# A change to a kernel

A Trainium2 kernel in raw Bass. Each change is traced through the code before it is run; then its result is given, and at the end why.

## The inputs

From the reference program:

~~~python
D_MODEL = 1024
BATCH = 1
SEQ = 1024
DEPTH = 1
CHUNK = 64
Q_BLOCK = 128
PLE_DIM = 256
D_FF = 4 * D_MODEL
EPS = 1e-6
GLA_HEADS = 4
GLA_DK = D_MODEL // 16
GLA_DV = D_MODEL // 8
GLA_GATE_RANK = 16
GLA_TAU = 16.0
GLA_WIDTH = GLA_HEADS * GLA_DV
MLA_HEADS = 8
MLA_NOPE = 64
MLA_ROPE = 32
MLA_V = 64
MLA_QK = MLA_NOPE + MLA_ROPE
MLA_Q_RANK = 256
MLA_KV_RANK = 128
MLA_WIDTH = MLA_HEADS * MLA_V
ROPE_THETA = 10000.0
D_MIX = GLA_WIDTH + MLA_WIDTH
IN_SPLITS = (GLA_HEADS * GLA_DK, GLA_HEADS * GLA_DK, GLA_WIDTH, GLA_GATE_RANK,
             GLA_WIDTH, MLA_Q_RANK, MLA_KV_RANK, MLA_ROPE)
D_IN = (GLA_HEADS * GLA_DK * 2 + GLA_WIDTH * 2 + GLA_GATE_RANK
        + MLA_Q_RANK + MLA_KV_RANK + MLA_ROPE)
POOL_WINDOWS = (2, 4, 8, 16)
N_POOL_GROUPS = len(POOL_WINDOWS)
POOL_WIDTH = D_MODEL // 2
POOL_GC = POOL_WIDTH // N_POOL_GROUPS
HEAD_DIM = 64
N_Q_HEADS = (D_MODEL // 2) // HEAD_DIM
N_KV_HEADS = 2
GROUP = N_Q_HEADS // N_KV_HEADS
WINDOW = 128
BLOCK = 128
def setup_inputs(seed=0):
    out = dict(first_inputs(seed))
    for name, value in second_inputs(seed + 1).items():
        if name != "x":
            out[name + "_2"] = value
    return out
def setup_inputs(seed=0):
    import zlib
    import numpy as np
    out = dict(_drawn_inputs(seed))
    spreads = {}
    factors = {'gla_gate_b': 2.89,
     'mla_q_norm': 6.879,
     'mla_kv_norm': 3.632,
     'qk_norm_q': 6.492,
     'qk_norm_k': 6.408,
     'ple_norm': 14.731,
     'b_ple_gate': 14.937,
     'b_in_2': 4.556,
     'attn_sinks_2': 8.0,
     'gla_gate_w2': 3.274,
     'gla_out_norm': 3.25}
    for name, (base, spread) in spreads.items():
        noise = np.random.default_rng([zlib.crc32(name.encode()), seed]).standard_normal(out[name].shape)
        drawn = base * np.exp(spread * noise) if base else spread * noise
        out[name] = __import__('jax').numpy.asarray(drawn.astype(out[name].dtype))
    for name, factor in factors.items():
        out[name] = (out[name] * factor).astype(out[name].dtype)
    return out
~~~

## The kernel

This version passes the check below. Parts that the changes do not touch are left out, as marked.

~~~python
import math
from contextlib import ExitStack
import concourse.bass as bass
import numpy as np
from concourse import mybir
F32 = mybir.dt.float32
F32R = mybir.dt.float32r
I32 = mybir.dt.int32
ACT = mybir.ActivationFunctionType
ALU = mybir.AluOpType
AX_X = mybir.AxisListType.X
P = 128
S = 1024
D = 1024
DT = D // P
HALF = 512
# ... lines 17 to 19 left out
GH, GDK, GDV, GRANK = 4, 64, 128, 16
NCH = S // CHUNK
MH, NOPE, ROPE, QKD = 8, 64, 32, 96
LEVELS = [32, 16, 8, 4, 2, 1]
PIECES = [(qt, c0, min((qt + 1) * P - c0, HALF)) for qt in range(WIN) for c0 in range(0, (qt + 1) * P, HALF)]
PIECES_T = [(half, kt, max(half * HALF, kt * P), (half + 1) * HALF - max(half * HALF, kt * P))
            for half in range(2) for kt in range(4 * half + 4)]
HD, NQ, NKV = 64, 8, 2
POOL_W = (2, 4, 8, 16)
NEG = -1e30
B_PP, B_WIN, B_WOUT, B_MLP1 = 0, 2, 18, 26
B_GATE, B_WIN2, B_MRG, B_WO2, B_MLP2, B_END = 90, 98, 108, 132, 140, 204
O_PP, O_WIN, O_WOUT, O_UP1, O_H1, O_GATE, O_WIN2, O_Y, O_WO2, O_UP2, O_H2 = (
    0, 2, 10, 18, 26, 58, 66, 74, 82, 90, 98)
C_ATTN, C_MLP, C_PLE, C_BPLE, C_MIXPRE, C_MIXPOST, C_MLPPRE, C_MLPPOST = range(0, 64, 8)
C_BIN, C_POOLS, C_GATEB, C_GOUT, C_QN, C_KVN, C_QKQ, C_QKK, C_SINK = 64, 90, 94, 96, 97, 99, 100, 101, 102
NCOL = 110
def build(nc, t):
    ctx = ExitStack()
    with ctx:
        base = (nc.sbuf_base + 31) // 32 * 32
        nc.bump_sbuf(int(207.75 * 1024) + base - nc.sbuf_base)
        def at(name, shape, kb, dt=F32):
            return nc.alloc_sbuf_tensor_at(name, shape, dt, offset=base + int(kb * 1024))
        def sem(name):
            return ctx.enter_context(nc.semaphore(name))
        XB, PB, QB_, WB, TB, RB, CB = 0, 32, 96, 160, 184, 192, 204
        X = at("X", [P, DT, S], XB)
        opP_hi, opP_lo = at("opP_hi", [P, DT, S], PB, F32R), at("opP_lo", [P, DT, S], PB + 32, F32R)
        opQ_hi, opQ_lo = at("opQ_hi", [P, DT, S], QB_, F32R), at("opQ_lo", [P, DT, S], QB_ + 32, F32R)
# ... lines 50 to 56 left out
        ident = at("ident", [P, P], CB + 0.5)
        col = at("col", [P, NCOL], CB + 1)
        small = at("small", [P, 64], CB + 1.5)
# ... lines 60 to 63 left out
        Z = at("Z", [P, 16, S], QB_)
        VT = at("VT", [P, WIN, 512], XB)
        Bc, E = at("Bc", [P, 2, S], XB + 16), at("E", [P, 2, S], XB + 24)
        KE = [at("KE0", [P, 2, S], TB), at("KE1", [P, 2, S], QB_ + 32)]
# ... lines 68 to 75 left out
        QX = at("QX", [P, 2, S], PB + 40)
        SQG = at("SQG", [P, 2, S], PB + 48)
        decay = small[:, 8:40]
        head_root = [KE[h // 2][:, h % 2, :] for h in range(GH)]
        head_gate = [E[:, 0, :], E[:, 1, :], Bc[:, 0, :], Bc[:, 1, :]]
        LSQ = at("LSQ", [P, 3, S], XB)
        LRT = at("LRT", [P, 2, S], XB + 16)
        QK = at("QK", [P, 2, 2, S], XB)
        SQ = at("SQ", [P, 2, S], XB + 16)
        SW = at("SW", [P, 2, S], XB + 24)
        RR = at("RR", [P, 2, S], PB)
        CT, SN = at("CT", [P, S], PB + 8), at("SN", [P, S], PB + 12)
        PT = at("PT", [P, 4, HALF], PB + 32)
        VA = at("VA", [P, 2, WIN, P], PB + 40)
# ... lines 90 to 105 stand in the diff
        O2 = at("O2", [P, 512], QB_ + 61)
        S2 = at("S2", [P, NQ, 256], QB_)
        P2 = at("P2", [P, NQ, 256], QB_ + 8)
        PT2 = at("PT2", [P, NQ, 2, P], QB_ + 40)
        kb2 = at("kb2", [P, 2, 256], QB_ + 48)
        mask2 = at("mask2", [P, 2, 256], QB_ + 50)
        qb2 = at("qb2", [P, 2, 4, P], RB + 8)
        wpool = at("wpool", [P, 4, P], RB + 4)
        icnt = at("icnt", [P, 4, 16], CB + 1.75)
        m8, e8, d8, r8 = (small[:, 48 + 0:56], small[:, 56:64], small[:, 8:16], small[:, 16:24])
        nm8 = small[:, 24:32]
        Xre = at("Xre", [P, DT, S], PB + 32)
        ps = ctx.enter_context(nc.psum_tensor("ps", [P, 8, HALF], F32))
        def banks(a, n):
            return ps[:, a:a + n, :].rearrange("p a b -> p (a b)")
# ... lines 121 to 123 left out
        operand_hi, operand_ready = sem("operand_hi"), sem("operand_ready")
        sq_done, ssq_done, stat_done, r_done = sem("sq_done"), sem("ssq_done"), sem("stat_done"), sem("r_done")
        x_landed = [sem(f"x_landed{k}") for k in range(DT)]
        x_back = [sem("x_back0"), sem("x_back1")]
        p_landed, cst_landed, ones_set = sem("p_landed"), sem("cst_landed"), sem("ones_set")
        pp_mm, pp_evac, pp_spilled = sem("pp_mm"), sem("pp_evac"), sem("pp_spilled")
        act_step, dve_step, pool_step = sem("act_step"), sem("dve_step"), sem("pool_step")
        relu_sq = sem("relu_sq")
        pp_back, gated, pp_used, x_upd = sem("pp_back"), sem("gated"), sem("pp_used"), sem("x_upd")
        y_stored = sem("y_stored")
        g = {n: sem("gla_" + n) for n in (
# ... lines 135 to 145 stand in the diff
        class Link:
            def __init__(self, eng, steps):
                self.eng, self.steps, self.n = eng, steps, 0
            def __call__(self, ins):
                ins.then_inc(self.steps, 1)
                self.n += 1
                self.eng.wait_ge(self.steps, self.n)
        def tile(ap, n):
            return ap[:, n, :] if isinstance(n, int) else ap[:, bass.ds(n, 1), :].rearrange("p a b -> p (a b)")
        def stream(eng, b0, n, body, n0=0):
            with eng.Fori(0, n // 2) as i:
                for j in range(2):
                    body(i * 2 + (b0 + j), i + b0 // 2, i * 2 + (n0 + j), j)
        block = ctx.enter_context(nc.Block())
        @block.sync
        def _(sp):
# ... lines 162 to 169 left out
            def head_weights(h, slot):
                if not isinstance(h, int) or h >= 2:
                    sp.wait_ge(m["job"], h * 12 - 20)
                sp.dma_start(wq_h[:, slot, :], t["w_uq"][bass.ds(h * P, P), :]).then_inc(m[f"w{slot}"], 16)
                sp.dma_start(wk_h[:, slot, :], t["w_uk"][bass.ds(h * P, P), :]).then_inc(m[f"w{slot}"], 16)
            def swap(h, slot):
                sp.wait_ge(m["nrm"], h * 2 + 2)
                if not isinstance(h, int) or h >= 1:
                    sp.wait_ge(m["rope"], h)
                sp.dma_start(SW[64:80, :, :], QK[80:96, slot, :, :]).then_inc(m["swap"], 16)
                sp.dma_start(SW[80:96, :, :], QK[64:80, slot, :, :]).then_inc(m["swap"], 16)
# ... lines 181 to 202 left out
        def _(pool):
            link = Link(pool, pool_step)
            pool.dma_start(col[:, :], t["cols"]).then_inc(cst_landed, 16)
            pool.dma_start(ident[:, :], t["ident"]).then_inc(cst_landed, 16)
            pool.dma_start(p_f[:, :, :], t["pT"].rearrange("(k p) n -> p k n", p=P)).then_inc(p_landed, 16)
            for k in range(DT):
# ... lines 209 to 216 left out
            pool.dma_start(gw2[0:GRANK, :], t["gw2"]).then_inc(g["w2"], 16)
            pool.dma_start(lmask[:, :, :], t["lmask"]).then_inc(g["consts"], 16)
            pool.dma_start(dmask[:, :], t["dmask"]).then_inc(g["consts"], 16)
            pool.wait_ge(stat_done, 1)
            link(pool.memset(reset[:, :], 1.0))
# ... lines 222 to 233 stand in the diff
            pool.wait_ge(m["consts"], 2)
            pool.memset(VA[:, 1, :, 0:64], 1.0).then_inc(m["consts"], 1)
            pool.wait_ge(m["consts"], 3)
# ... lines 237 to 243 stand in the diff
                    .then_inc(m["swn"], 1)
            pool.wait_ge(pp_spilled, 16)
            pool.wait_ge(operand_ready, O_H1 + 32)
            pool.dma_start(T[:, 1, :], t["pp_spill"][0:P, :]).then_inc(pp_back, 16)
            with pool.Fori(1, DT) as i:
# ... lines 249 to 251 left out
            pool.wait_ge(x_upd, DT)
            pool.dma_start(t["x_spill"].rearrange("(k p) n -> p k n", p=P), X[:, :, :]).then_inc(s["spill"], 16)
            pool.wait_ge(mm_done, B_WIN2)
            pool.dma_start(tabC[:, :], t["tabC"]).then_inc(s["consts"], 16)
            pool.dma_start(tabS[:, :], t["tabS"]).then_inc(s["consts"], 16)
# ... lines 257 to 275 stand in the diff
            for k in range(DT):
                pool.dma_start(Xre[:, k, :], t["x_spill"][k * P:(k + 1) * P, :]).then_inc(x_landed[k], 16)
            pool.wait_ge(s["mt"], DT)
            pool.dma_start(t["x_spill"].rearrange("(k p) n -> p k n", p=P), X[:, :, :]).then_inc(x2_spilled, 16)
            pool.wait_ge(x2_spilled, 16)
            pool.wait_ge(mm_done, B_MLP2 + 56)
            for k in range(DT):
                pool.dma_start(Xre[:, k, :], t["x_spill"][k * P:(k + 1) * P, :]).then_inc(x_landed[k], 16)
            for k in range(DT):
                pool.wait_ge(fin, k + 1)
                pool.dma_start(t["out"][k * P:(k + 1) * P, :], X[:, k, :]).then_inc(y_stored, 16)
            pool.wait_ge(y_stored, 16 * DT)
        @block.scalar
        def _(act):
            link = Link(act, act_step)
            def w_high(b, turn, slot):
# ... lines 292 to 294 left out
                act.activation(w_hi[:, slot, :], w_stage[:, slot, :], ACT.Copy).then_inc(w_hi_done, 1)
            def settle(done=ones_set, value=4):
                act.wait_ge(done, value)
# ... lines 298 to 301 left out
            def square(src, norm, n, waited=False):
                if not waited:
                    square_free(norm, n)
                act.activation(sqs[:, :], src, ACT.Square).then_inc(sq_done, 1)
            def one(ap, n):
                return ap[:, n:n + 1] if isinstance(n, int) else ap[:, bass.ds(n, 1)]
            def high(hi, src, cbase, n):
                settle()
                act.activation(tile(hi, n), src, ACT.Copy, scale=one(col, n + cbase)).then_inc(operand_hi, 1)
# ... lines 311 to 318 left out
            for k in range(2):
                act.activation(p_hi[:, k, :], p_f[:, k, :], ACT.Copy).then_inc(operand_hi, 1)
# ... lines 321 to 388 left out
            def evacuate(h, slot, j):
                bank, half = 6 + j % 2, slice(j % 2 * HALF, (j % 2 + 1) * HALF)
                act.wait_ge(m["job"], h * 12 + (j + 1))
                if j < 4:
                    rows = QKD if j < 2 else NOPE
# ... lines 394 to 413 left out
            def head(h, slot, more):
# ... lines 415 to 424 left out
            act.sem_inc(m["exp"], 2)
# ... lines 426 to 433 left out
            act.sem_inc(m["jev"], 2)
# ... lines 435 to 481 left out
            def gate_step(b, turn, n, slot):
# ... lines 483 to 485 left out
                act.activation(T[:, 0, :], T[:, 0, :], ACT.Sigmoid, bias=one(col, n + C_BPLE)).then_inc(gated, 1)
# ... lines 487 to 492 left out
            def win2_step(b, turn, n, slot):
                next_high(b, turn, slot)
                act.wait_ge(evac_done, b + 1)
                settle()
                act.activation(tile(Z2, n), tile(Z2, n), ACT.Identity, bias=one(col, n + C_BIN)).then_inc(s["z"], 1)
            stream(act, B_WIN2, 10, win2_step)
            act.wait_ge(s["spill"], 16)
            for gi in range(4):
                act.wait_ge(s["pmm"], gi + 1)
                act.activation(X[:, gi, :], banks(2 * (gi % 2), 2), ACT.Copy,
                               scale=col[:, C_POOLS + gi:C_POOLS + gi + 1]).then_inc(s["y"], 1)
            for w in range(2):
                act.wait_ge(s["vtr"], w + 1)
                act.activation(vpad[:, 1 + 4 * w:5 + 4 * w, :].rearrange("p a b -> p (a b)"), ps[:, 4 + w, :], ACT.Copy)\
                   .then_inc(s["vtc"], 1)
            act.wait_ge(s["rope"], 2)
            act.wait_ge(r_done, 4)
            def blocks_in(n, slot):
                if not isinstance(n, int) or n >= 2:
                    act.wait_ge(s["qk"], n - 1)
                cols = bass.ds(n * P, P)
# ... lines 514 to 561 stand in the diff
                    act.wait_ge(mm_done, B_WO2)
                act.activation(opQ_hi[:, k, :], X[:, k, :], ACT.Copy).then_inc(operand_hi, 1)
            def wo2_step(b, turn, n, slot):
                next_high(b, turn, slot)
                act.wait_ge(evac_done, b + 1)
                square(tile(X, n), 4, n)
            act.wait_ge(operand_ready, O_UP2)
            stream(act, B_WO2, 8, wo2_step)
            inverse_root(4, B_MLP2)
            for k in range(DT):
                act.wait_ge(s["mt"], k + 1)
                high(opP_hi, X[:, k, :], C_MLPPRE, k)
                square(X[:, k, :], 5, k)
            act.wait_ge(s["mt"], DT)
# ... lines 576 to 588 left out
        def _(v):
            link = Link(v, dve_step)
# ... lines 591 to 598 left out
            def low(hi, lo, src, count, n, cbase=None):
                v.wait_ge(operand_hi, n + (count + 1))
                h = tile(hi, n).bitcast(F32)
                if cbase is None:
                    ins = v.tensor_tensor(tile(lo, n), src, h, ALU.subtract)
                else:
                    ins = v.scalar_tensor_tensor(tile(lo, n), src, one(col, n + cbase), h, ALU.mult, ALU.subtract)
                ins.then_inc(operand_ready, 1)
# ... lines 607 to 637 left out
            v.tensor_tensor(LSQ[:, 0, :], LSQ[:, 0, :], LSQ[:, 1, :], ALU.add).then_inc(m["lat"], 1)
# ... lines 639 to 684 left out
            def states(pr):
                v.wait_ge(g["upd"], pr + 1)
                for c in range(NCH - 1):
# ... lines 688 to 690 left out
                    v.scalar_tensor_tensor(ST8[:, pr, c + 1, :], ST8[:, pr, c, :], decay[:, pr * NCH + c:pr * NCH + c + 1],
                                           u, ALU.mult, ALU.add).then_inc(g["states"], 1)
            def exponents(lv):
# ... lines 694 to 702 left out
                v.tensor_tensor(En[:, :, 1, :], Bn[:, :, 1, :], mid, ALU.subtract).then_inc(g["lexp"], 1)
                v.tensor_tensor(En[:, :, 0, :], mid, Bn[:, :, 0, :], ALU.subtract).then_inc(g["lexp"], 1)
            def factors(lv):
# ... lines 706 to 713 left out
                v.scalar_tensor_tensor(QE[lv % 2][:, :].rearrange("p (n l) -> p n l", l=size), qn[:, :, 1, :],
                                       GDK ** -0.5, En[:, :, 1, :], ALU.mult, ALU.mult).then_inc(g["lq"], 1)
                v.tensor_tensor(KE[lv % 2][:, :, :], k_t, E[:, :, :], ALU.mult).then_inc(g["lk"], 1)
# ... lines 717 to 734 left out
                    factors(lv + 1)
                merge(lv, 1)
                if lv == 0:
                    states(1)
            for h in range(GH):
# ... lines 740 to 753 stand in the diff
            link(v.tensor_scalar(kf[rows, :], ang[rows, :], 1.0 / (2 * math.pi), None, ALU.mult))
            link(v.tensor_copy(ki[rows, :], kf[rows, :]))
            link(v.tensor_copy(kf[rows, :], ki[rows, :]))
            c1 = 6.28125
            c2 = float(np.float32(np.round((2 * math.pi - c1) * 2 ** 20) / 2 ** 20))
            c3 = 2 * math.pi - c1 - c2
            for c in (c1, c2, c3):
# ... lines 761 to 769 stand in the diff
                    qk = QK[0:QKD, slot, a, :]
                    gain = col[0:QKD, C_QKQ + a:C_QKQ + a + 1]
                    v.scalar_tensor_tensor(qk, qk, gain, RR[0:QKD, a, :], ALU.mult, ALU.mult).then_inc(m["nrm"], 1)
            def rotate(h, slot):
# ... lines 774 to 779 stand in the diff
                v.tensor_tensor(qk, qk, SW[rows, :, :], ALU.add).then_inc(m["rope"], 1)
            def maximum(h, u):
                qt, c0, width = PIECES[u]
                sc = ps[:, u % 2, 0:width]
                v.wait_ge(m["scores"], h * 12 + (u + 1))
                if c0 + width == (qt + 1) * P:
                    v.memset(sc[0:64, width - 64:width], NEG).then_inc(m["corner"], 1)
                    v.wait_ge(m["corner"], h * 8 + (qt + 1))
                dst = mx8[:, qt:qt + 1] if c0 == 0 else mxb[:, qt - 4:qt - 3]
                v.tensor_reduce(dst, sc, AX_X, ALU.max).then_inc(m["red"], 1)
            def output(h, n, slot, half):
                o, sums = slice(64 * slot, 64 * slot + 64), slice(64 - 64 * slot, 128 - 64 * slot)
                v.wait_ge(m["pv"], h * 12 + (8 if half == 0 else 16))
                v.wait_ge(m["ofree"], h * 2 + (2 + half))
                v.reciprocal(T[o, half, 0:HALF], ps[sums, 4 + half, :]).then_inc(m["inv"], 1)
                v.wait_ge(m["inv"], h * 2 + (1 + half))
                dst = Z[o, 8 + n, half * HALF:(half + 1) * HALF] if isinstance(n, int) else \
                    Z[o, bass.ds(n + 8, 1), half * HALF:(half + 1) * HALF].rearrange("p a b -> p (a b)")
                v.tensor_tensor(dst, ps[o, 4 + half, :], T[o, half, 0:HALF], ALU.mult).then_inc(m["ofree"], 1)
            def head(h, n, n_before, slot, first, more):
                for u in range(12):
                    maximum(h, u)
                    if u == 3:
                        v.wait_ge(m["red"], h * 12 + 6)
                        v.sem_inc(m["mx"], 1)
# ... lines 805 to 807 left out
                v.tensor_tensor(mx8[:, 4:8], mx8[:, 4:8], mxb, ALU.max).then_inc(m["mx"], 1)
# ... lines 809 to 813 left out
            v.sem_inc(m["red"], 2)
            v.sem_inc(m["ofree"], 2)
            v.wait_ge(m["lat"], 4)
            normalise(0, 0)
            rotate(0, 0)
            for k in range(4):
                v.wait_ge(operand_hi, O_WOUT + k + 1)
                v.tensor_tensor(opP_lo[:, 4 + k, :], Z[:, 12 + k, :], opP_hi[:, 4 + k, :].bitcast(F32), ALU.subtract)\
                 .then_inc(operand_ready, 1)
# ... lines 823 to 875 left out
            def acc_down(b, turn, n, slot):
                next_low(b, turn, slot)
                v.wait_ge(mm_done, b + 1)
                v.tensor_tensor(tile(X, n), tile(X, n), banks(2 * slot, 2), ALU.add).then_inc(evac_done, 1)
            def first_down(b, turn, n, slot):
                next_low(b, turn, slot)
                v.wait_ge(mm_done, b + 1)
                v.tensor_copy(tile(X, n), banks(2 * slot, 2)).then_inc(evac_done, 1)
# ... lines 884 to 893 left out
            def gate_step(b, turn, n, slot):
                next_low(b, turn, slot)
                v.wait_ge(mm_done, b + 1)
                v.tensor_tensor(T[:, 0, :], banks(2 * slot, 2), R[:, :], ALU.mult).then_inc(evac_done, 1)
                v.wait_ge(gated, n + 1)
                v.wait_ge(pp_back, n * 16 + 16)
                v.tensor_tensor(T[:, 0, :], T[:, 0, :], T[:, 1, :], ALU.mult).then_inc(pp_used, 1)
                v.wait_ge(pp_used, n + 1)
                v.tensor_tensor(tile(X, n), tile(X, n), T[:, 0, :], ALU.add).then_inc(x_upd, 1)
                v.wait_ge(x_upd, n + 1)
                low(opP_hi, opP_lo, tile(X, n), O_WIN2, n, C_MIXPRE)
                add_square(3, n)
            stream(v, B_GATE, 8, gate_step)
            v.wait_ge(r_done, 4)
            v.wait_ge(mm_done, B_WIN2)
            def win2_step(b, turn, n, slot):
# ... lines 910 to 918 stand in the diff
                while step < width:
                    dst = T[:, slot, :]
                    v.tensor_copy(dst[:, 0:step], src[:, 0:step]).then_inc(dve_step, 1)
                    link.n += 1
                    link(v.tensor_tensor(dst[:, step:S], src[:, step:S], src[:, 0:S - step], ALU.add))
# ... lines 924 to 948 stand in the diff
                mk = mask2[:, 0 if first else 1, :]
                v.scalar_tensor_tensor(S2[:, :, :], banks(0, 4).rearrange("p (h k) -> p h k", k=256), HD ** -0.5,
                                       bc(mk.unsqueeze(1), [P, NQ, 256]), ALU.mult, ALU.add).then_inc(s["sc"], 1)
                v.wait_ge(s["sc"], n * 5 + 1)
                v.tensor_reduce(m8, S2[:, :, :], AX_X, ALU.max).then_inc(s["sc"], 1)
                v.wait_ge(s["sc"], n * 5 + 2)
                v.tensor_tensor(m8, m8, sink, ALU.max).then_inc(s["sc"], 1)
                v.wait_ge(s["sc"], n * 5 + 3)
# ... lines 957 to 986 stand in the diff
                    o = 3 * j + 2
                    b = i * 6 + (B_MRG + o)
                    next_low(b, None, o % 2)
                    v.wait_ge(mm_done, b + 1)
                    v.wait_ge(s["sig"], n * 2 + 2)
                    v.tensor_tensor(T[:, 0, :], T[:, 0, :], banks(4, 2), ALU.mult).then_inc(s["ptmp"], 1)
                    v.tensor_tensor(T[:, 1, :], T[:, 1, :], banks(6, 2), ALU.mult).then_inc(s["ptmp"], 1)
# ... lines 994 to 999 stand in the diff
            zero_squares(4)
            def wo2_step(b, turn, n, slot):
                next_low(b, turn, slot)
                v.wait_ge(mm_done, b + 1)
                v.tensor_copy(tile(X, n), banks(2 * slot, 2)).then_inc(evac_done, 1)
                add_square(4, n)
            stream(v, B_WO2, 8, wo2_step)
# ... lines 1007 to 1009 left out
            for k in range(DT):
                v.scalar_tensor_tensor(X[:, k, :], X[:, k, :], col[:, C_MIXPOST + k:C_MIXPOST + k + 1], R[:, :],
                                       ALU.mult, ALU.mult).then_inc(dve_step, 1)
                link.n += 1
                v.wait_ge(dve_step, link.n)
                v.wait_ge(x_landed[k], 32)
                v.tensor_tensor(X[:, k, :], X[:, k, :], Xre[:, k, :], ALU.add).then_inc(s["mt"], 1)
                v.wait_ge(s["mt"], k + 1)
                low(opP_hi, opP_lo, X[:, k, :], O_UP2, k, C_MLPPRE)
                add_square(5, k)
            def down2():
# ... lines 1021 to 1026 left out
                v.tensor_tensor(X[:, 7, :], X[:, 7, :], banks(2, 2), ALU.add).then_inc(evac_done, 1)
# ... lines 1028 to 1031 left out
            for k in range(DT):
# ... lines 1033 to 1035 left out
                v.tensor_tensor(X[:, k, :], X[:, k, :], Xre[:, k, :], ALU.add).then_inc(fin, 1)
        @block.tensor
        def _(pe):
            def product(psum, wslot, wcols, hi, lo, ks, ready=None, by_tile=False):
                for x, k in enumerate(ks):
                    if ready is not None:
                        pe.wait_ge(operand_ready, ready(k))
# ... lines 1043 to 1180 left out
            def job(g):
# ... lines 1182 to 1207 left out
            def scores_of(h, slot, u):
                qt, c0, width = PIECES[u]
# ... lines 1210 to 1221 left out
            def scores_t(h, slot, more, u):
                half, kt, q0, width = PIECES_T[u]
# ... lines 1224 to 1232 left out
            def values(h, slot, u):
                half, kt, q0, width = PIECES_T[u]
# ... lines 1235 to 1240 left out
            def head(h, slot, more):
# ... lines 1242 to 1256 left out
            pe.sem_inc(m["pv"], 4)
            for j in range(10):
                make(0, 0, j)
            pe.wait_ge(m["job"], 10)
            pe.sem_inc(m["job"], 2)
# ... lines 1262 to 1266 left out
            pe.wait_ge(m["exp"], 12 * MH + 2)
# ... lines 1268 to 1282 left out
            for gi in range(4):
                pe.wait_ge(s["pool"], gi + 1)
                if gi >= 2:
                    pe.wait_ge(s["y"], gi - 1)
# ... lines 1287 to 1289 left out
                mm.then_inc(s["pmm"], 1)
            pe.wait_ge(s["z"], 10)
            for w in range(2):
                for x in range(4):
                    mm = pe.transpose(ps[:, 4 + w, x * P:(x + 1) * P], Z2[:, 9, (4 * w + x) * P:(4 * w + x + 1) * P], ident[:, :])
                mm.then_inc(s["vtr"], 1)
            pe.wait_ge(s["vtc"], 2)
            pe.wait_ge(s["zero"], 2)
            pe.wait_ge(s["y"], 4)
            def scores2(n, slot):
                pe.wait_ge(s["blk"], n * 2 + 2)
                if not isinstance(n, int) or n >= 1:
                    pe.wait_ge(s["sc"], n * 5 - 4)
                for par in range(2):
                    for i in range(4):
                        h = 4 * par + i
# ... lines 1306 to 1327 stand in the diff
                        mm = pe.matmul(ps[:, 7, h * HD:(h + 1) * HD], PT2[:, h, kt, :],
# ... lines 1329 to 1347 stand in the diff
                        o = 3 * j + q
                        b = i * 6 + (B_MRG + o)
                        dense(opP_hi, opP_lo, None)(b, None, None, o % 2)
                    o = 3 * j + 2
                    b = i * 6 + (B_MRG + o)
                    pe.wait_ge(w_lo_done, b + 1)
                    pe.wait_ge(s["mrg"], i * 2 + (j + 1))
                    product(4, o % 2, wcols, opQ_hi, opQ_lo, range(4), lambda k: O_Y + k + 1)
                    product(6, o % 2, lambda x: wcols(x + 4), opQ_hi, opQ_lo, range(4, 8), lambda k: O_Y + k + 1)\
                        .then_inc(mm_done, 1)
            stream(pe, B_WO2, 8, dense(opQ_hi, opQ_lo, lambda k: O_WO2 + k + 1))
            statistic(4)
            mlp(B_MLP2, 5, opP_hi, opP_lo, O_UP2, opQ_hi, opQ_lo, O_H2)
            statistic(6)
def _layout(i):
    c = np.ascontiguousarray
    f = {k: np.asarray(v) for k, v in i.items()}
    def blocks(w):
# ... lines 1366 to 1368 left out
    q, k, v, low, r, cq, ckv, kr = np.split(w_in, np.cumsum([256, 256, 512, 16, 512, 256, 128]), axis=1)
    z = np.zeros((D, 48), np.float32)
    misc = np.concatenate([low, z, kr, z[:, :32]], axis=1)
# ... lines 1372 to 1377 left out
        for gi in range(4):
# ... lines 1379 to 1387 left out
    stream = np.concatenate(
# ... lines 1389 to 1405 left out
    ukv = f["mla_w_ukv"][0].reshape(P, 8, 2, 64)
    tok = np.arange(P)
    lmask = np.zeros((P, len(LEVELS), CHUNK), np.int32)
    for lv, size in enumerate(LEVELS):
        tt = np.concatenate([np.arange(n * 2 * size + size, (n + 1) * 2 * size) for n in range(P // (2 * size))])
        lmask[:, lv] = (tok[:, None] // (2 * size) == tt[None] // (2 * size)) & (tok[:, None] % (2 * size) < size)
    inv = (10000.0 ** (-np.arange(0, 32, 2, dtype=np.float32) / np.float32(32))).astype(np.float32)
    inv2 = (500000.0 ** (-np.arange(0, 16, 2, dtype=np.float32) / np.float32(16))).astype(np.float32)
    a2 = (np.arange(S, dtype=np.float32)[None] * inv2[:, None]).astype(np.float32)
    tabC, tabS = np.ones((P, S), np.float32), np.zeros((P, S), np.float32)
    for o in (0, 64):
        tabC[o:o + 8] = tabC[o + 8:o + 16] = np.cos(a2)
        tabS[o:o + 8], tabS[o + 8:o + 16] = -np.sin(a2), np.sin(a2)
    rel = tok[:, None] + P - np.arange(256)[None]
    band = (rel >= 0) & (rel < 128)
    mask2 = np.stack([np.where(band & (np.arange(256) >= P)[None], 0, NEG), np.where(band, 0, NEG)], 1).astype(np.float32)
    icnt = np.stack([1.0 / np.minimum(np.arange(16) + 1, w) for w in POOL_W]).astype(np.float32)
    return {
# ... lines 1424 to 1431 stand in the diff
        "icnt": c(np.broadcast_to(icnt[None], (P, 4, 16))), "w_pool": c(f["w_pool_2"][0].transpose(1, 0, 2)),
    }
def kernel(**inputs):
    import concourse.bacc as bacc
    from concourse.bass_utils import run_bass_kernel_spmd as run
# ... lines 1437 to 1446 left out
~~~

## The check

Each version is built for the chip and then run in the instruction-level simulator with its race detector on. The run must end, and the outputs must be finite and agree with the reference within bounds. A version can fail by a data race, a semaphore race, a deadlock, NaN or inf, wrong values, a read of memory that it has not written, or a refusal by the build. The simulator fills memory that was never written with NaN and refuses most reads of bytes that still belong to an earlier tile.

## Change 1, to the kernel above

~~~diff
--- before.py
+++ after.py
@@ -90,16 +90,15 @@
         wq_h = at("wq_h", [P, 2, 192], RB)
         wk_h = at("wk_h", [P, 2, 64], RB + 1.5)
         wv_m = at("wv_m", [P, 512], RB + 2)
-        freq = at("freq", [P, 1], QB_ + 20)
-        sgn = at("sgn", [P, 1], QB_ + 20.03125)
+        freq = small[:, 52:53]
         mrow = at("mrow", [P, P], QB_ + 20.5)
-        pos_i = at("pos_i", [P, S], QB_ + 24, I32)
-        ang, kf, ki = at("ang", [P, S], XB + 16), at("kf", [P, S], XB + 20), at("ki", [P, S], XB + 24, I32)
+        pos_i = at("pos_i", [P, S], XB + 28, I32)
+        ang, kf, ki = at("ang", [P, S], PB + 56), at("kf", [P, S], PB + 60), at("ki", [P, S], XB + 24, I32)
         mx8 = small[:, 40:48]
         mxb = small[:, 48:52]
         Z2 = at("Z2", [P, 10, S], QB_)
         tabC, tabS = at("tabC", [P, S], QB_ + 40), at("tabS", [P, S], QB_ + 44)
-        swq = at("swq", [P, 4, S], QB_)
+        swq = at("swq", [P, 4, S], XB + 16)
         swk = at("swk", [P, S], QB_ + 48)
         kpad = at("kpad", [P, P + S], QB_ + 52)
         vpad = at("vpad", [P, WIN + 1, P], QB_ + 56.5)
@@ -135,11 +134,11 @@
             "consts", "w2", "logit", "lin", "soft", "cum", "exps", "kdec", "ln", "tr", "trc", "upd", "states",
             "lexp", "lq", "lk", "lmm", "lcp", "out", "oraw", "sq", "nst", "rn", "sig", "gated", "fin")}
         m = {n: sem("mla_" + n) for n in (
-            "w0", "w1", "wv", "misc", "consts", "stat", "r", "lat", "tab", "angle", "sin", "job", "jev", "sq", "rr", "nrm",
+            "w0", "w1", "wv", "misc", "consts", "stat", "r", "lat", "angle", "sin", "job", "jev", "sq", "rr", "nrm",
             "swap", "swn", "rope", "scores", "corner", "red", "mx", "st", "exp", "pv", "inv", "ofree", "krot", "ln")}
         s = {n: sem("swa_" + n) for n in (
-            "consts", "z", "pool", "ptmp", "pmm", "y", "vtr", "vtc", "zero", "swap", "rope", "blk", "qk", "sc", "mx",
-            "exp", "den", "tra", "tca", "trb", "tcb", "pv", "on", "otr", "otc", "spill", "sig", "mrg", "mt")}
+            "consts", "z", "pool", "ptmp", "pmm", "y", "vtr", "vtc", "zero", "swap", "rope", "swn", "blk", "qk", "sc", "mx",
+            "exp", "den", "tra", "tca", "pv", "on", "otr", "otc", "spill", "sig", "mrg", "mt")}
         fin, x2_spilled = sem("fin"), sem("x2_spilled")
         def bc(ap, shape):
             return ap.to_broadcast(shape)
@@ -222,12 +221,10 @@
             pool.memset(reset[:, :].rearrange("p (c k) -> p c k", k=CHUNK)[:, :, 0:1], 0.0).then_inc(g["cum"], 1)
             pool.wait_ge(evac_done, B_WOUT)
             pool.dma_start(wv_m[:, :], t["w_uv"]).then_inc(m["wv"], 16)
-            pool.wait_ge(g["out"], GH)
+            pool.dma_start(freq[64:96, :], t["freq"]).then_inc(m["misc"], 16)
             pool.wait_ge(g["gated"], GH)
+            pool.dma_start(pos_i[64:96, :], t["positions"].partition_broadcast(ROPE)).then_inc(m["misc"], 16)
             pool.wait_ge(g["fin"], GH)
-            pool.dma_start(freq[64:96, :], t["freq"]).then_inc(m["misc"], 16)
-            pool.dma_start(sgn[64:96, :], t["sgn"]).then_inc(m["misc"], 16)
-            pool.dma_start(pos_i[64:96, :], t["positions"].partition_broadcast(ROPE)).then_inc(m["misc"], 16)
             pool.memset(QK[96:97, :, 1, :], -1.0).then_inc(m["consts"], 1)
             pool.wait_ge(m["consts"], 1)
             pool.memset(VA[:, 0, :, 64:128], 1.0).then_inc(m["consts"], 1)
@@ -237,7 +234,7 @@
             pool.memset(mrow[0:1, 0:64], 0.0).then_inc(m["consts"], 1)
             pool.wait_ge(m["consts"], 4)
             pool.memset(mrow[0:1, 64:128], NEG).then_inc(m["consts"], 1)
-            pool.wait_ge(m["tab"], 2)
+            pool.wait_ge(m["sin"], 2)
             with pool.Fori(0, MH) as h:
                 pool.wait_ge(m["swap"], h * 32 + 32)
                 pool.tensor_tensor(SW[64:96, :, :], SW[64:96, :, :], bc(SN[64:96, :].unsqueeze(1), [ROPE, 2, S]), ALU.mult)\
@@ -257,19 +254,21 @@
             pool.dma_start(icnt[:, :, :], t["icnt"]).then_inc(s["consts"], 16)
             pool.wait_ge(r_done, 4)
             pool.dma_start(wpool[:, :, :], t["w_pool"]).then_inc(s["consts"], 16)
+            pool.wait_ge(s["spill"], 16)
             pool.memset(kpad[:, 0:P], 0.0).then_inc(s["zero"], 1)
             pool.memset(vpad[:, 0, :], 0.0).then_inc(s["zero"], 1)
             pool.memset(swk[:, :], 0.0).then_inc(s["zero"], 1)
-            pool.wait_ge(s["pool"], 4)
-            pool.wait_ge(s["pmm"], 4)
             pool.memset(swq[:, :, :], 0.0).then_inc(s["zero"], 1)
             pool.wait_ge(s["zero"], 4)
-            pool.wait_ge(s["z"], 9)
-            for a in (0, 64):
-                for u, v in ((a, a + 8), (a + 8, a)):
-                    pool.dma_start(swq[u:u + 8, :, :], Z2[v:v + 8, 4:8, :]).then_inc(s["swap"], 16)
-                    pool.dma_start(swk[u:u + 8, :], Z2[v:v + 8, 8, :]).then_inc(s["swap"], 16)
-            pool.wait_ge(s["rope"], 2)
+            for z, sw, tiles in ((8, swq[:, :, :], slice(4, 8)), (9, swk[:, :].unsqueeze(1), slice(8, 9))):
+                pool.wait_ge(s["z"], z)
+                for a in (0, 64):
+                    for u, v in ((a, a + 8), (a + 8, a)):
+                        pool.dma_start(sw[u:u + 8], Z2[v:v + 8, tiles, :]).then_inc(s["swap"], 16)
+            pool.wait_ge(s["swap"], 128)
+            pool.wait_ge(s["consts"], 64)
+            for sw, n in ((swq[:, :, :], 4), (swk[:, :].unsqueeze(1), 1)):
+                pool.tensor_tensor(sw, sw, bc(tabS[:, :].unsqueeze(1), [P, n, S]), ALU.mult).then_inc(s["swn"], 1)
             pool.dma_start(mask2[:, :, :], t["mask2"]).then_inc(s["consts"], 16)
             pool.wait_ge(mm_done, B_WO2)
             pool.wait_ge(s["spill"], 16)
@@ -514,48 +513,60 @@
                 settle()
                 act.activation(qb2[:, slot, :, :], Z2[:, 4:8, cols], ACT.Copy).then_inc(s["blk"], 1)
                 act.activation(kb2[:, slot, :], kpad[:, bass.ds(n * P, 2 * P)], ACT.Copy).then_inc(s["blk"], 1)
-            def attend(n, slot, more):
-                if more:
-                    blocks_in(n + 1, 1 - slot)
+            def weights(n):
                 act.wait_ge(s["mx"], n + 1)
                 if not isinstance(n, int) or n >= 1:
-                    act.wait_ge(s["trb"], n)
+                    act.wait_ge(s["tra"], n * 4)
                     act.wait_ge(s["den"], n)
                 for h in range(NQ):
                     act.activation(P2[:, h, :], S2[:, h, :], ACT.Exp, bias=nm8[:, h:h + 1], accum_out=d8[:, h:h + 1])\
                        .then_inc(s["exp"], 1)
                 act.activation(e8, m8, ACT.Exp).then_inc(s["exp"], 1)
-                for name, half in (("tra", 0), ("trb", 1)):
-                    act.wait_ge(s[name], n + 1)
-                    if half == 0 and (not isinstance(n, int) or n >= 1):
+            def attend(n, slot, more, blocks):
+                for q in range(4):
+                    act.wait_ge(s["tra"], n * 4 + (q + 1))
+                    if q == 0 and (not isinstance(n, int) or n >= 1):
                         act.wait_ge(s["pv"], n)
-                    act.activation(PT2[:, 4 * half:4 * half + 4, :, :].rearrange("p a b c -> p (a b c)"), banks(4, 2), ACT.Copy)\
-                       .then_inc(s["tca" if half == 0 else "tcb"], 1)
+                    act.activation(PT2[:, 2 * q:2 * q + 2, :, :].rearrange("p a b c -> p (a b c)"), ps[:, 4 + q % 2, :],
+                                   ACT.Copy).then_inc(s["tca"], 1)
+                if more:
+                    weights(n + 1)
+                if blocks:
+                    blocks_in(n + 2, slot)
                 act.wait_ge(s["otr"], n + 1)
                 settle()
                 act.activation(X[:, 4:8, bass.ds(n * P, P)], ps[:, 6, :].rearrange("p (a b) -> p a b", a=4), ACT.Copy)\
                    .then_inc(s["otc"], 1)
             blocks_in(0, 0)
-            attend(0, 0, True)
+            blocks_in(1, 1)
+            weights(0)
             with act.Fori(0, 3) as i:
-                attend(i * 2 + 1, 1, True)
-                attend(i * 2 + 2, 0, True)
-            attend(7, 1, False)
-            act.wait_ge(s["y"], 4)
-            act.wait_ge(s["otc"], 8)
-            for k in range(DT):
+                attend(i * 2, 0, True, True)
+                attend(i * 2 + 1, 1, True, True)
+            attend(6, 0, True, False)
+            attend(7, 1, False, False)
+            def split_y(k):
+                if k == 0:
+                    act.wait_ge(s["y"], 4)
+                if k == 4:
+                    act.wait_ge(s["otc"], 8)
                 act.activation(opQ_hi[:, k, :], X[:, k, :], ACT.Copy).then_inc(operand_hi, 1)
-            act.wait_ge(operand_ready, O_WO2)
-            with act.Fori(0, 4) as i:
+            def merged(i, first):
                 for j in range(2):
                     for q in range(3):
                         o = 3 * j + q
                         next_high(i * 6 + (B_MRG + o), i * 3 + (B_MRG + o) // 2, o % 2)
+                        if first and o < 2:
+                            for k in range(4 * o, 4 * o + 4):
+                                split_y(k)
                         if q < 2:
                             act.wait_ge(evac_done, i * 6 + (B_MRG + o + 1))
                             settle()
                             act.activation(T[:, q, :], T[:, q, :], ACT.Sigmoid,
                                            bias=one(col, i * 2 + (C_BIN + 10 + 8 * q + j))).then_inc(s["sig"], 1)
+            merged(0, True)
+            with act.Fori(1, 4) as i:
+                merged(i, False)
             for k in range(DT):
                 act.wait_ge(s["mrg"], k + 2)
                 if k == 0:
@@ -740,14 +751,7 @@
                 gr = Z[:, 12 + h, :]
                 v.wait_ge(g["sig"], h + 1)
                 v.tensor_tensor(gr, gr, head_gate[h], ALU.mult).then_inc(g["gated"], 1)
-            for h in range(GH):
-                o, gr = Z[:, 4 + h, :], Z[:, 12 + h, :]
-                v.wait_ge(g["rn"], h + 1)
-                link(v.scalar_tensor_tensor(o, o, col[:, C_GOUT:C_GOUT + 1], head_root[h], ALU.mult, ALU.mult))
-                v.wait_ge(g["gated"], h + 1)
-                v.tensor_tensor(gr, gr, o, ALU.mult).then_inc(g["fin"], 1)
-            v.wait_ge(m["misc"], 48)
-            v.wait_ge(m["job"], 10)
+            v.wait_ge(m["misc"], 32)
             rows = slice(64, 96)
             link(v.tensor_copy(ang[rows, :], pos_i[rows, :]))
             link(v.tensor_scalar(ang[rows, :], ang[rows, :], freq[rows, :], None, ALU.mult))
@@ -761,9 +765,12 @@
                 link(v.scalar_tensor_tensor(ang[rows, :], kf[rows, :], -c, ang[rows, :], ALU.mult, ALU.add))
             pi32 = float(np.nextafter(np.float32(math.pi), np.float32(0)))
             v.tensor_scalar(ang[rows, :], ang[rows, :], pi32, -pi32, ALU.min, ALU.max).then_inc(m["angle"], 1)
-            v.wait_ge(m["sin"], 2)
-            v.tensor_scalar(SN[rows, :], SN[rows, :], sgn[rows, :], None, ALU.mult).then_inc(m["tab"], 1)
-            v.sem_inc(m["tab"], 1)
+            for h in range(GH):
+                o, gr = Z[:, 4 + h, :], Z[:, 12 + h, :]
+                v.wait_ge(g["rn"], h + 1)
+                link(v.scalar_tensor_tensor(o, o, col[:, C_GOUT:C_GOUT + 1], head_root[h], ALU.mult, ALU.mult))
+                v.wait_ge(g["gated"], h + 1)
+                v.tensor_tensor(gr, gr, o, ALU.mult).then_inc(g["fin"], 1)
             def normalise(h, slot):
                 v.wait_ge(m["rr"], h + 1)
                 for a in range(2):
@@ -774,6 +781,8 @@
                 qk = QK[rows, slot, :, :]
                 v.wait_ge(m["nrm"], h * 2 + 2)
                 v.wait_ge(m["swap"], h * 32 + 32)
+                if isinstance(h, int) and h == 0:
+                    v.wait_ge(m["sin"], 2)
                 v.tensor_tensor(qk, qk, bc(CT[rows, :].unsqueeze(1), [ROPE, 2, S]), ALU.mult).then_inc(m["angle"], 1)
                 v.wait_ge(m["angle"], h + 2)
                 v.wait_ge(m["swn"], h + 1)
@@ -910,9 +919,8 @@
                 next_low(b, turn, slot)
                 v.wait_ge(mm_done, b + 1)
                 v.tensor_tensor(tile(Z2, n), banks(2 * slot, 2), R[:, :], ALU.mult).then_inc(evac_done, 1)
-            stream(v, B_WIN2, 10, win2_step)
-            v.wait_ge(s["consts"], 64)
-            for gi, width in enumerate(POOL_W):
+            def pooled(gi):
+                width = POOL_W[gi]
                 v.wait_ge(s["z"], gi + 1)
                 u = Z2[:, gi, :]
                 src, step, slot = u, 1, 0
@@ -924,25 +932,33 @@
                     src, step, slot = dst, step * 2, 1 - slot
                 head = T[:, slot, 0:16]
                 link(v.tensor_tensor(head, src[:, 0:16], icnt[:, gi, :], ALU.mult))
-                link(v.scalar_tensor_tensor(src[:, 16:S], src[:, 16:S], 1.0 / width, u[:, 16:S], ALU.mult, ALU.subtract))
-                link(v.tensor_tensor(src[:, 0:16], head, u[:, 0:16], ALU.subtract))
-                v.tensor_copy(u, src).then_inc(s["pool"], 1)
+                v.tensor_tensor(u[:, 0:16], head, u[:, 0:16], ALU.subtract).then_inc(dve_step, 1)
+                link.n += 1
+                v.scalar_tensor_tensor(u[:, 16:S], src[:, 16:S], 1.0 / width, u[:, 16:S], ALU.mult, ALU.subtract)\
+                 .then_inc(s["pool"], 1)
                 v.wait_ge(s["pool"], gi + 1)
-            for a, (z, sw) in enumerate(((Z2[:, 4:8, :], swq[:, :, :]), (Z2[:, 8:9, :], swk[:, :].unsqueeze(1)))):
-                n = 4 if a == 0 else 1
-                v.wait_ge(s["swap"], 128)
-                v.tensor_tensor(sw, sw, bc(tabS[:, :].unsqueeze(1), [P, n, S]), ALU.mult).then_inc(dve_step, 1)
-                link.n += 1
-                link(v.tensor_tensor(z, z, bc(tabC[:, :].unsqueeze(1), [P, n, S]), ALU.mult))
-                if a == 0:
-                    v.tensor_tensor(z, z, sw, ALU.add).then_inc(s["rope"], 1)
-                else:
-                    v.wait_ge(s["zero"], 1)
-                    v.tensor_tensor(kpad[:, P:P + S], Z2[:, 8, :], swk[:, :], ALU.add).then_inc(s["rope"], 1)
+                v.wait_ge(dve_step, link.n)
+            for n in range(0, 10, 2):
+                if n:
+                    if n == 2:
+                        v.wait_ge(s["consts"], 64)
+                    pooled(n // 2 - 1)
+                for j in range(2):
+                    win2_step(B_WIN2 + n + j, None, n + j, j)
+            v.wait_ge(s["swap"], 128)
+            q_z = Z2[:, 4:8, :]
+            v.wait_ge(s["z"], 9)
+            v.tensor_tensor(Z2[:, 8, :], Z2[:, 8, :], tabC[:, :], ALU.mult).then_inc(dve_step, 1)
+            link.n += 1
+            link(v.tensor_tensor(q_z, q_z, bc(tabC[:, :].unsqueeze(1), [P, 4, S]), ALU.mult))
+            v.wait_ge(s["swn"], 1)
+            v.tensor_tensor(q_z, q_z, swq[:, :, :], ALU.add).then_inc(s["rope"], 1)
+            v.wait_ge(s["swn"], 2)
+            v.tensor_tensor(kpad[:, P:P + S], Z2[:, 8, :], swk[:, :], ALU.add).then_inc(s["rope"], 1)
             v.wait_ge(s["rope"], 2)
             v.wait_ge(s["consts"], 80)
             sink = col[:, C_SINK:C_SINK + NQ]
-            def attend(n, slot, first):
+            def shift(n, first):
                 v.wait_ge(s["qk"], n + 1)
                 if not isinstance(n, int) or n >= 1:
                     v.wait_ge(s["exp"], n * 9)
@@ -957,30 +973,38 @@
                 v.tensor_scalar(nm8, m8, -1.0, None, ALU.mult).then_inc(s["sc"], 1)
                 v.wait_ge(s["sc"], n * 5 + 4)
                 v.tensor_tensor(m8, sink, m8, ALU.subtract).then_inc(s["mx"], 1)
+            def reciprocals(n):
                 v.wait_ge(s["exp"], n * 9 + 9)
+                if not isinstance(n, int) or n >= 1:
+                    v.wait_ge(s["on"], n)
                 v.tensor_tensor(r8, d8, e8, ALU.add).then_inc(s["sc"], 1)
                 v.wait_ge(s["sc"], n * 5 + 5)
                 v.reciprocal(r8, r8).then_inc(s["den"], 1)
+            def output2(n):
                 v.wait_ge(s["den"], n + 1)
                 v.wait_ge(s["pv"], n + 1)
                 if not isinstance(n, int) or n >= 1:
                     v.wait_ge(s["otr"], n)
                 v.tensor_tensor(O2[:, :].rearrange("p (h d) -> p h d", d=HD), ps[:, 7, :].rearrange("p (h d) -> p h d", d=HD),
                                 bc(r8.unsqueeze(2), [P, NQ, HD]), ALU.mult).then_inc(s["on"], 1)
-            attend(0, 0, True)
+            shift(0, True)
+            reciprocals(0)
             with v.Fori(0, 7) as i:
-                attend(i + 1, 0, False)
-            v.wait_ge(s["otc"], 8)
-            for k in range(DT):
-                low(opQ_hi, opQ_lo, X[:, k, :], O_Y, k)
+                shift(i + 1, False)
+                output2(i)
+                reciprocals(i + 1)
+            output2(7)
             v.sem_inc(s["mrg"], 1)
-            with v.Fori(0, 4) as i:
+            def merged(i, first):
                 for j in range(2):
                     n = i * 2 + j
                     for q in range(2):
                         o = 3 * j + q
                         b = i * 6 + (B_MRG + o)
                         next_low(b, None, o % 2)
+                        if first and o < 2:
+                            for k in range(4 * o, 4 * o + 4):
+                                low(opQ_hi, opQ_lo, X[:, k, :], O_Y, k)
                         v.wait_ge(mm_done, b + 1)
                         v.wait_ge(s["mrg"], n + 1)
                         v.tensor_tensor(T[:, q, :], banks(2 * (o % 2), 2), R[:, :], ALU.mult).then_inc(evac_done, 1)
@@ -994,6 +1018,9 @@
                     v.wait_ge(s["ptmp"], n * 2 + 2)
                     v.sem_inc(evac_done, 1)
                     v.tensor_tensor(tile(X, n), T[:, 0, :], T[:, 1, :], ALU.add).then_inc(s["mrg"], 1)
+            merged(0, True)
+            with v.Fori(1, 4) as i:
+                merged(i, False)
             v.wait_ge(s["mrg"], DT + 1)
             for k in range(DT):
                 low(opQ_hi, opQ_lo, X[:, k, :], O_WO2, k)
@@ -1306,22 +1333,28 @@
                         mm = pe.matmul(banks(0, 4)[:, h * 256:(h + 1) * 256], qb2[64 * par:64 * par + 64, slot, i, :],
                                        kb2[64 * par:64 * par + 64, slot, :], start=True, stop=True)
                 mm.then_inc(s["qk"], 1)
-            def attend(n, slot, more):
-                pe.wait_ge(s["exp"], n * 9 + 9)
-                for name, done, half in (("tra", "tcb", 0), ("trb", "tca", 1)):
-                    if half == 1:
-                        pe.wait_ge(s[done], n + 1)
-                    elif not isinstance(n, int) or n >= 1:
-                        pe.wait_ge(s[done], n)
-                    for h in range(4 * half, 4 * half + 4):
-                        for kt in range(2):
-                            mm = pe.transpose(banks(4, 2)[:, ((h % 4) * 2 + kt) * P:((h % 4) * 2 + kt + 1) * P],
-                                              P2[:, h, kt * P:(kt + 1) * P], ident[:, :])
-                    mm.then_inc(s[name], 1)
+            def outputs_t(n):
+                pe.wait_ge(s["on"], n + 1)
+                if not isinstance(n, int) or n >= 1:
+                    pe.wait_ge(s["otc"], n)
+                for f in range(4):
+                    mm = pe.transpose(ps[:, 6, f * P:(f + 1) * P], O2[:, f * P:(f + 1) * P], ident[:, :])
+                mm.then_inc(s["otr"], 1)
+            def attend(n, slot, first, more):
                 if more:
                     scores2(n + 1, 1 - slot)
-                pe.wait_ge(s["tcb"], n + 1)
-                if not isinstance(n, int) or n >= 1:
+                if not first:
+                    outputs_t(n - 1)
+                pe.wait_ge(s["exp"], n * 9 + 9)
+                for q in range(4):
+                    if not first or q >= 2:
+                        pe.wait_ge(s["tca"], n * 4 + (q - 1))
+                    for x in range(4):
+                        mm = pe.transpose(ps[:, 4 + q % 2, x * P:(x + 1) * P], P2[:, 2 * q + x // 2, x % 2 * P:(x % 2 + 1) * P],
+                                          ident[:, :])
+                    mm.then_inc(s["tra"], 1)
+                pe.wait_ge(s["tca"], n * 4 + 4)
+                if not first:
                     pe.wait_ge(s["on"], n)
                 for h in range(NQ):
                     for kt in range(2):
@@ -1329,19 +1362,14 @@
                                        vpad[:, bass.ds(n + kt, 1), (h // 4) * HD:(h // 4 + 1) * HD].rearrange("p a b -> p (a b)"),
                                        start=(kt == 0), stop=(kt == 1))
                 mm.then_inc(s["pv"], 1)
-                pe.wait_ge(s["on"], n + 1)
-                if not isinstance(n, int) or n >= 1:
-                    pe.wait_ge(s["otc"], n)
-                for f in range(4):
-                    mm = pe.transpose(ps[:, 6, f * P:(f + 1) * P], O2[:, f * P:(f + 1) * P], ident[:, :])
-                mm.then_inc(s["otr"], 1)
             scores2(0, 0)
-            attend(0, 0, True)
+            attend(0, 0, True, True)
             with pe.Fori(0, 3) as i:
-                attend(i * 2 + 1, 1, True)
-                attend(i * 2 + 2, 0, True)
-            attend(7, 1, False)
-            pe.wait_ge(s["otc"], 8)
+                attend(i * 2 + 1, 1, False, True)
+                attend(i * 2 + 2, 0, False, True)
+            attend(7, 1, False, False)
+            outputs_t(7)
+            pe.wait_ge(s["sc"], 40)
             with pe.Fori(0, 4) as i:
                 for j in range(2):
                     for q in range(2):
@@ -1424,8 +1452,8 @@
         "w_stream": c(stream), "xT": c(f["x"][0].T), "pT": c(f["p"][0, 0].T), "cols": c(cols),
         "ident": np.eye(P, dtype=np.float32), "lmask": lmask,
         "dmask": (np.eye(P) * GDK ** -0.5).astype(np.float32), "gw2": c(f["gla_gate_w2"][0]),
-        "w_uv": c(ukv[:, :, 1].reshape(P, 512)), "freq": np.tile(inv, 2)[:, None],
-        "sgn": np.repeat(np.float32([-1, 1]), 16)[:, None], "positions": c(f["positions"][0].astype(np.int32)),
+        "w_uv": c(ukv[:, :, 1].reshape(P, 512)), "freq": np.concatenate([-inv, inv])[:, None],
+        "positions": c(f["positions"][0].astype(np.int32)),
         "w_uq": c(f["mla_w_uq"][0].reshape(2, P, 8, 96).transpose(2, 1, 0, 3).reshape(8 * P, 192)),
         "w_uk": c(ukv[:, :, 0].transpose(1, 0, 2).reshape(8 * P, 64)),
         "tabC": tabC, "tabS": tabS, "mask2": mask2,
~~~

### Trace

1. The hunks in order.
 - Buffers: `freq` becomes `small[:, 52:53]` and `sgn` goes. `pos_i` moves to XB+28, `ang`/`kf` to PB+56/60, `swq` to XB+16.
 - Semaphores: `m["tab"]`, `s["trb"]` and `s["tcb"]` go; `s["swn"]` is new.
 - Pool, MLA: `freq` and `pos_i` loads come earlier, the `g["out"]` wait goes, and `m["tab"]` becomes `m["sin"]`.
 - Pool, window attention: `s["spill"]` wait before the memsets, swap DMAs split by `s["z"]`, two Pool multiplies by `tabS` incrementing `swn`, `s["rope"]` wait gone before the `mask2` load.
 - Scalar: `weights`/`attend`/`split_y`/`merged` are pipelined, with `tra`/`tca` counted by quarters.
 - Vector: angles come before `fin`, and the `SN` sign multiply goes. `pooled` is interleaved with WIN2, and `shift`/`reciprocals`/`output2` and `merged` are reordered.
 - Tensor: `outputs_t` is delayed by a block, banks 4 and 5 alternate, and `s["sc"]` 40 replaces `otc` 8.
 - Host: `freq` is signed and `sgn` dropped.

2. `pos_i` covers XB+28 to XB+32, which is `E[:, 1, :]`, also `head_gate[1]`; `ki` covers XB+24 to XB+28, `head_gate[0]`. Can the load land under a gate still being read? It follows `pool.wait_ge(g["gated"], GH)`, so all four gate products are complete. `ki` is written by Vector after `v.wait_ge(m["misc"], 32)`, two full DMA counts. Closed.

3. `ang` and `kf` lie at PB+56 to PB+64, above `SQG` (PB+48 to 56) and `VA` (PB+40 to 48), inside `opP_lo` tiles 6 and 7. The printed rewrite of those tiles comes after `rotate(0, 0)`, which has `v.wait_ge(m["sin"], 2)`. Lines 68 to 75 and 321 to 388 are left out, so other tenants of PB+56, and Scalar's place for the sine, cannot be read off. Column 52 of `small` lies past `mxb` (48 to 52) and is reused by `m8` only in the window attention.

4. Is the sign right without `sgn`? The host gives `np.concatenate([-inv, inv])`, so rows 64 to 79 hold a negated angle, whose sine is negated; cosine is even. `SN` is read by Pool after `m["sin"]` 2 and `CT` by Vector after the same. Closed on the printed lines.

5. `swq` at XB+16 to XB+32 is `X` tiles 4 to 7. The memset follows `r_done` 4 and `s["spill"]` 16, so the DMA reading X has landed and norm 3's squares are summed. Vector's `low` of X tile 7 is issued before `add_square(3, 7)` on a queue that the Trainium skill's ScalarE and VectorE pages call strict FIFO. Scalar writes X tiles 4 to 7 again only after `act.wait_ge(s["rope"], 2)`, by when `swq` has been read. Closed.

6. The swap loop: `z` 8 means tiles 0 to 7 are biased, so `Z2[.., 4:8, :]` is ready; `z` 9 adds tile 8. There are two passes of four DMAs, each +16, giving 128, with `pool.wait_ge(s["swap"], 128)` after. The memsets they overwrite are complete by `s["zero"]` 4. `s["consts"]` 64 is tabC, tabS, icnt and wpool, and `mask2` is issued only after that count, so 64 cannot be met by it. The Pool multiplies have SBUF operands only and are legal for GpSimd.

7. Next comes the line after the multiplies:
 `pool.tensor_tensor(sw, sw, bc(tabS...)).then_inc(s["swn"], 1)`
 `pool.dma_start(mask2[:, :, :], t["mask2"]).then_inc(s["consts"], 16)`
 Where is `mask2`? `at("mask2", [P, 2, 256], QB_ + 50)`: 2 × 256 × 4 = 2048 bytes, QB_+50 to QB_+52. `swk` is `at("swk", [P, S], QB_ + 48)`: 4096 bytes, QB_+48 to QB_+52. So `mask2` covers columns 512 to 1023 of `swk` in all 128 partitions.
 Before the change, `pool.wait_ge(s["rope"], 2)` stood between, and the second `rope` increment comes from the last reader of `swk`. The wait is removed, and the hunk shows nothing in its place.

8. Does another wait order that DMA after the reader? The reader is `v.tensor_tensor(kpad[:, P:P + S], Z2[:, 8, :], swk[:, :], ALU.add)`, behind `v.wait_ge(s["swn"], 2)`. That count comes from Pool's second multiply. The DMA is issued right after this multiply and waits on neither `swn` nor `rope`. Vector's `v.wait_ge(s["consts"], 80)` comes after the addition and orders only later reads of `mask2`. Nothing orders the DMA's write with Vector's read.
 Pool's own multiply, reading and writing `swk`, is not waited on either. The skill's GPSIMD page says a completion gates only what waits on the instruction's semaphore. The DMA's write is therefore unordered with that multiply too. Both conflicts hold on every schedule, since the missing edge does not depend on timing.
 If the mask landed before the addition, `kpad` would also receive mask values of 0 and -1e30.

9. `kb2` (QB_+48 to 50) also lies over `swk`, but Scalar writes it after `s["rope"]` 2, so that part is ordered.

10. Does the pipelined attention deadlock before that? The race is earlier, but briefly: PE `attend(n)` issues `scores2(n+1)`, which needs `blk` of n+1. Scalar issues blocks 0 and 1 first and `blocks_in(n + 2)` before waiting `otr` n+1. PE gives that `otr` in `attend(n+1)` after `scores2(n+2)`. Vector runs shift(n+1), output2(n), reciprocals(n+1); `pv` n+1 needs only exp 9n+9 and the copies. At n=7 `outputs_t(7)` follows the last `pv`. `sc` runs 5 per block to 40, matching PE's final wait. No cycle.

11. `tra`/`tca`: at n=0, q=2 waits `tca` 1 and q=3 waits 2. At n=3, q=0 waits 11, which is the copy of block 2's q=2 in the same bank 4. At n=7, q=3 waits 30, block 7's q=1. The bank alternation is ordered. `P2` is rewritten after `tra` n*4. `split_y(0)` overwrites S2/P2 space only after Scalar has passed `otr` 8.

12. Vector's WIN2 interleave: `pooled(0)` follows tiles 0 and 1 and waits `z` 1, which Scalar gives after the evacuation; `consts` 64 does not depend on Vector's pooling. No cycle.

13. Weighing: step 3 leaves unseen lines, with nothing printed against them. Step 8 is a certain unordered overlap in SBUF: the `mask2` DMA against Pool's multiply and Vector's read of `swk`. Wrong values would only follow from it, and the race detector meets the access first. The forecast is a data race in the window-attention setup.

Verdict before the run: it fails with a data race (chance of passing: 3 in 100).

### Result

The version failed with a data race.

~~~text
RaceCondition: Single-core race (core 0)
WRITE(mask2_116) without proper synchronization with prior op WRITE(swk_108) which is Pool instruction #76, but this WRITE is only synchronized with Pool instructions through #66. The current op is SDMA packets on SWDGE queue 0 (qPoolDynamic) engines 0,1,2,3,4,5,6,7,8,9,10,11,12,13,14,15 (#39 on engine 0).
Prior Instruction I-437 :  PL TensorTensor out=[dt.float32@swk_108_set:[[1024, 128], [1, 1024]]] in=[dt.float32@swk_108_set:[[1024, 128], [1, 1024]], dt.float32@tabS_106_set:[[1024, 128], [1, 1024]]] op=AluOpType.mult  update:S[swa_swn]++1
Current Instruction I-438 :  PL DMACopy out=[dt.float32@mask2_116_set:[[512, 128], [1, 512]]] in=[dt.float32@in_mask2_set:[[512, 128], [1, 512]]] queue=qPoolDynamic mode=Copy oob_is_err=True cce_op=AluOpType.bypass single_packet=False ant_dge_precooked=False  update:S[swa_consts]+=16
~~~

## Trying a fix

Steps 7 and 8 found it: I-438 writes mask2_116 over swk_108, unordered with I-437, Pool #76. Pool needs s["rope"] 2 again. Interleaving likewise lets s["pool"] 1 precede tile 8's evacuation from banks 0 and 1; PE likely needs evac_done 108.

~~~diff
--- before.py
+++ after.py
@@ -270,4 +270,5 @@
             for sw, n in ((swq[:, :, :], 4), (swk[:, :].unsqueeze(1), 1)):
                 pool.tensor_tensor(sw, sw, bc(tabS[:, :].unsqueeze(1), [P, n, S]), ALU.mult).then_inc(s["swn"], 1)
+            pool.wait_ge(s["rope"], 2)
             pool.dma_start(mask2[:, :, :], t["mask2"]).then_inc(s["consts"], 16)
             pool.wait_ge(mm_done, B_WO2)
@@ -1308,4 +1309,5 @@
             stream(pe, B_WIN2, 10, dense(opP_hi, opP_lo, lambda k: O_WIN2 + k + 1))
             pe.wait_ge(evac_done, B_MRG)
+            pe.wait_ge(evac_done, B_MRG)
             for gi in range(4):
                 pe.wait_ge(s["pool"], gi + 1)
~~~

Vector's second rope increment follows swn 2, so the restored wait covers both Pool multiplies and the kpad addition. Pool has already supplied both swn counts, so no cycle arises. B_MRG is 108, the count after WIN2's tenth evacuation, which depends on no pooling matmul. The main remaining risk is a hidden fault in the reordered attention or in the angle buffers that rest on left-out lines; the printed counts there agree. Chance of passing: 85 in 100.

The patched version passed the check.

The run confirms that the restored `s["rope"]` wait cures the race. It undoes one dropped line: the `mask2` load again waits for the `kpad` addition, so their overlap is given up. The added wait for `evac_done` 108 changes nothing. The patch's own context shows that PE already had `pe.wait_ge(evac_done, B_MRG)` directly before it, so the pooling matmuls were already ordered after WIN2's tenth evacuation and the try's guess that PE lacked this wait was wrong. The patched version was not run on a chip.

## Why change 1 failed

The deciding rule comes from the code, with the skill's GPSIMD page: completion gates only what waits on the instruction's semaphore, so issuing the load after the multiply does not order it. Before the change the overlap was protected by the second `rope` increment, which comes from the last reader of `swk`. A chip would be exposed too: the mask could reach `kpad`.

The trace in hindsight. Steps 7 and 8 decided it. The Vector read in step 8 is a second unordered access to the same bytes, not in the message; the restored wait orders both.

Step 10 is false where it says "`pv` n+1 needs only exp 9n+9 and the copies". PE's `attend(n)` first runs `scores2(n + 1)` and `outputs_t(n - 1)`, and waits `s["on"]` n before those matmuls. These are met earlier, so the absence of a cycle stands. Step 5 credits strict FIFO to the wrong pages: the statement is on the PSUM and TensorE pages. Its conclusion stands.

Step 12 looked only for a cycle. It passed over that `s["pool"]` 1 no longer implies that tiles 8 and 9 have left banks 0 to 3. This was no fault: the PE line `pe.wait_ge(evac_done, B_MRG)`, left out of the kernel as printed and visible in the patch's context, already held the pooling matmuls back.

That run settles, in the simulator, the doubts of steps 3, 5, 10 and 11, and the absence of a deadlock in step 12. Step 3 rested on left-out lines.

To carry over. When a change drops a wait before a load, lay the load's bytes over the buffers still in use, by work on the issuing queue too, and find what orders the load after their last writer and reader.
